# A change to a kernel

A Trainium2 kernel in raw Bass. Each change is traced through the code before it is run; then its result is given, and at the end why.

## The inputs

From the reference program:

~~~python
D_MODEL = 1024
BATCH = 1
SEQ = 256
DEPTH = 2
MEM_LEN = 256
EPS = 1e-6
N_EVEN = (DEPTH + 1) // 2
N_ODD = DEPTH // 2
MLSTM_HEADS = 4
MLSTM_DQK = 64
MLSTM_DV = 128
MLSTM_CHUNK = 64
GATE_SOFTCAP = 15.0
SB_HEADS = 4
SB_DH = 128
SB_BLOCK = 128
GDN_HEADS = 8
GDN_DK = 128
GDN_DV = 128
GDN_CONV = 4
GDN_CHUNK = 64
XA_HEADS = 4
XA_DH = D_MODEL // XA_HEADS
D_FF = 4 * D_MODEL
ML_QK = MLSTM_HEADS * MLSTM_DQK
ML_V = MLSTM_HEADS * MLSTM_DV
SB_W = SB_HEADS * SB_DH
AB_SIZES = (ML_QK, ML_QK, ML_V, ML_V, MLSTM_HEADS, MLSTM_HEADS, SB_W, SB_W, SB_W)
AB_IN = sum(AB_SIZES)
AB_OUT = ML_V + SB_W
GDN_QK = GDN_HEADS * GDN_DK
GDN_VW = GDN_HEADS * GDN_DV
GDN_CONV_CH = 2 * GDN_QK + GDN_VW
C_SIZES = (GDN_CONV_CH, GDN_VW, GDN_HEADS, GDN_HEADS)
C_IN = sum(C_SIZES)
HEAD_DIM = 64
ROPE_DIM = HEAD_DIM // 4
ROPE_THETA = 500000.0
N_FOX_HEADS = 8
N_DSA_HEADS = 8
N_MOBA_HEADS = D_MODEL // HEAD_DIM
DSA_KV_RANK = 128
DSA_NOPE_DIM = HEAD_DIM - ROPE_DIM
DSA_V_DIM = HEAD_DIM
def setup_inputs(seed=0):
    out = dict(first_inputs(seed))
    for name, value in second_inputs(seed + 1).items():
        if name != "x":
            out[name + "_2"] = value
    return out
def setup_inputs(seed=0):
    import zlib
    import numpy as np
    out = dict(_drawn_inputs(seed))
    spreads = {}
    factors = {'ab_b_i': 8.0,
     'ab_head_gain': 5.139,
     'c_head_gain': 6.787,
     'xa_norm': 8.0,
     'mem_norm': 8.0,
     'attn_norm_2': 5.035,
     'ffn_norm_2': 4.976,
     'final_norm_2': 2.839,
     'g_ckv_2': 8.0,
     'conv_b_2': 8.0}
    for name, (base, spread) in spreads.items():
        noise = np.random.default_rng([zlib.crc32(name.encode()), seed]).standard_normal(out[name].shape)
        drawn = base * np.exp(spread * noise) if base else spread * noise
        out[name] = jnp.asarray(drawn.astype(out[name].dtype))
    for name, factor in factors.items():
        out[name] = (out[name] * factor).astype(out[name].dtype)
    return out
~~~

## The kernel

This version passes the check below. Parts that the changes do not touch are left out, as marked.

~~~python
from contextlib import ExitStack
import numpy as np
import concourse.bass as bass
from concourse import mybir
F32 = mybir.dt.float32
F32R = mybir.dt.float32r
I32 = mybir.dt.int32
ACT = mybir.ActivationFunctionType
ALU = mybir.AluOpType
AX = mybir.AxisListType.X
P = 128
T = 256
TT = T // P
D = 1024
C = D // P
EPS = 1e-6
# ... lines 17 to 22 left out
BANKS = 4
ML_H, SB_H, GD_H, XA_H, FOX_H, DSA_H, IDX_H, MOBA_H = 4, 4, 8, 4, 8, 8, 4, 16
FF = 4096
FF2 = 2816
FF2_C = FF2 // P
TOPK = 64
# ... lines 29 to 52 left out
    at = 0
# ... lines 54 to 63 left out
    at = 0
# ... lines 65 to 73 left out
class Counts:
    def __init__(self, eng, sems):
        self.eng, self.sems, self.seen = eng, sems, {}
    def expect(self, name, n=1):
        self.seen[name] = self.seen.get(name, 0) + n
        return self.seen[name]
    def more(self, name, n=1):
        self.eng.wait_ge(self.sems(name), self.expect(name, n))
def build_program(nc, panels, consts_in, smalls_in, x_in, mem_in, pos_in, out):
    with ExitStack() as ctx:
        def sb(name, shape, dt=F32):
            return ctx.enter_context(nc.sbuf_tensor(name, shape, dt))
        sems = {}
        def sem(name):
            if name not in sems:
                sems[name] = ctx.enter_context(nc.semaphore(name))
            return sems[name]
        def sb_over(name, over, shape, dt, over_dt):
            with nc.sbuf_tensor(over, shape, over_dt) as other:
                pass
            return sb(name, shape, dt), other
        ring_hi = sb("ring_hi", [P, RING, PANEL * P], F32R)
        ring, ring_lo = sb_over("ring", "ring_lo", [P, RING, PANEL * P], F32, F32R)
        consts = sb("consts", [P, N_CONST])
        smalls = sb("smalls", [P, N_SMALL])
        xT = sb("xT", [P, C, T])
        x_hi = sb("x_hi", [P, C, T], F32R)
        x_lo = sb("x_lo", [P, C, T], F32R)
        memn = sb("memn", [P, C, T])
        sq = sb("sq", [P, C, T])
        scratch, mix_hi = sb_over("scratch", "mix_hi", [P, C, T], F32, F32R)
        mixT, mix_lo = sb_over("mixT", "mix_lo", [P, C, T], F32, F32R)
        WORK = 17208
        work, work_r = sb_over("work", "work_parts", [P, WORK], F32, F32R)
        rstd = sb("rstd", [P, 2, 2 * T])
# ... lines 109 to 114 stand in the diff
        def const(name, rows=P):
            at, n = CONSTS[name]
            return consts[0:rows, at:at + n]
        def small(name, rows=P):
            at, n = SMALLS[name]
            return smalls[0:rows, at:at + n]
        ident, tri, rot = const("ident"), const("tri"), const("rot")
        ones = const("ones")[:, 0:P]
        eps = const("eps")
# ... lines 124 to 132 left out
        def pair(ap):
            return ap.rearrange("p (a b) -> p a b", b=T)
# ... lines 135 to 177 left out
        ev = area(0, 17, T)
        EV_IQ, EV_IK, EV_KR, EV_CKV, EV_DQ, EV_FQ, EV_FK = 0, 2, 3, 4, 5, 9, 13
        fv, dv = (area(4352 + 1040 * i, 2 * 8, 65) for i in range(2))
        dk = area(6432, 4, T)
# ... lines 182 to 188 left out
        iw = area(13056, 2, 4)
        top8 = area(13064, 2, 8)
        rope_tmp = sq[:, 2:4, :]
        mo_q, mo_k, mo_v = area(0, 8, T), area(2048, 8, T), area(4096, 2 * 16, 65)
        mo_diag, mo_norm = area(6176, P), area(6176 + P, TT)
# ... lines 194 to 210 left out
        def _(sp):
            first = CONSTS["ident"][0]
            sp.dma_start(xT[:, :, :], x_in).then_inc(sem("stream_here"), 16)
# ... lines 214 to 220 left out
            sp.dma_start(memn[:, :, :], mem_in).then_inc(sem("memory_here"), 16)
# ... lines 222 to 229 left out
            sp.wait_ge(sem("renewed"), 2 * C)
            sp.dma_start(out, xT[:, :, :]).then_inc(sem("stored"), 16)
            sp.wait_ge(sem("stored"), 16)
        @block.gpsimd
        def _(pool):
# ... lines 235 to 248 left out
        norm_banks = []
        @block.tensor
        def _(pe):
            told = Counts(pe, sem)
            state = {"head": 0, "block": 0, "used": 0, "act": 0, "dve": 0}
            owner = {"act": [], "dve": []}
            def bank(who, freed_by):
                n = state[who]
                state[who] += 1
                if freed_by == "norm_used":
                    norm_banks.append(n)
                if n >= BANKS:
                    name, value = owner[who][n - BANKS]
                    pe.wait_ge(sem(name), value)
                owner[who].append((freed_by, told.expect(freed_by)))
                return (ps_act if who == "act" else ps_dve)[:, n % BANKS, :]
            def mm(o, lhsT, rhs, start, stop, full=None):
                ins = pe.matmul(o, lhsT, rhs, start=start, stop=stop, skip_group_check=True)
                mark(ins, full)
# ... lines 268 to 278 left out
            def project(who, freed_by, src, k_chunks, m_tiles, need=None, skip=(), then=None, after=None):
                for m0 in range(0, m_tiles, 2):
                    o = bank(who, freed_by)
                    for m in range(m0, m0 + 2):
                        half, k = o[:, (m - m0) * T:(m - m0 + 1) * T], 0
                        while k < k_chunks:
                            n, b0 = divmod(state["block"], PANEL)
                            s, blocks = n % RING, min(PANEL - b0, k_chunks - k)
                            state["block"] += blocks
                            if m in skip:
                                pe.wait_ge(sem("lo_made"), 2 * n + 2)
                                state["used"] += 1
                                k += blocks
                                continue
                            arriving = need and m == 0
                            if b0 == 0 and not arriving:
                                pe.wait_ge(sem("hi_made"), n + 1)
                            for i in range(2):
                                for b in range(b0, b0 + blocks):
                                    kk, cols = k + b - b0, slice(b * P, (b + 1) * P)
                                    last = kk == k_chunks - 1
                                    if i == 0:
                                        if arriving:
                                            need(kk)
                                            low_ready(n, b)
                                        mm(half, ring_hi[:, s, cols], src[0][:, kk, :], kk == 0, False)
                                        mm(half, ring_hi[:, s, cols], src[1][:, kk, :], False, False)
                                    if i == 1 and not arriving:
                                        low_ready(n, b)
                                    if i == (0 if arriving else 1):
                                        state["used"] += b == PANEL - 1
                                        full = last and (m == m0 + 1 or m + 1 in skip)
                                        mm(half, ring_lo[:, s, cols], src[0][:, kk, :], False, last,
                                           who if full else None)
                            k += blocks
                    if then and m0 == 0:
                        then()
                    if after:
                        after(m0 // 2)
# ... lines 318 to 337 left out
            def narrow(o, w, src, lo, hi, who=None):
                for k in range(C):
                    mm(o, w[:, k, lo:hi], src[:, k, :], k == 0, k == C - 1, who if k == C - 1 else None)
            def norm_sums(added=0):
                o = bank("act", "norm_used")
                chunks = ([0, 1] if added else []) + list(range(2 * added, C))
                for k in chunks:
                    if k == 0 and added:
                        told.more("squares_added")
                    elif k % 2 == 0:
                        told.more("squared")
                    mm(o[:, 0:T], ones, sq[:, k, :], k == 0, k == chunks[-1], "act" if k == chunks[-1] else None)
            def pairs_of(name):
                def need(k):
                    if k % 2 == 0:
                        told.more(name)
                return need
            x_parts, mix_parts = (x_hi, x_lo), (mix_hi, mix_lo)
# ... lines 356 to 371 left out
                        pe.wait_ge(sem("act_out"), at[h])
# ... lines 373 to 381 left out
            def attend(name, pairs, keys, values, bias=None):
                at = {}
                feats = told.seen.get("mix_lo", 0)
                for s in range(pairs + 4):
# ... lines 386 to 406 left out
                        pe.wait_ge(sem("act_out"), at[p])
# ... lines 408 to 415 left out
                    if s >= 4:
                        p = s - 4
                        pe.wait_ge(sem("head_scaled"), told.seen["head_scaled"] - min(1, pairs + 3 - s))
# ... lines 419 to 423 left out
            def out_project_chunks(feats):
                project("dve", "resid", mix_parts, C, 8, need=lambda k: pe.wait_ge(sem("mix_lo"), feats + k + 1))
# ... lines 426 to 428 left out
            def xa():
                project("dve", "xa_q", x_parts, C, 8, need=pairs_of("stream_parts"),
                        then=lambda: norm_sums(added=4))
                pe.wait_ge(sem("xa_q"), told.seen["xa_q"])
# ... lines 433 to 442 left out
            def mlp(l):
                hidden_from[f"w1_{l}"] = state["dve"] % BANKS
                project("dve", "hidden", x_parts, C, FF // P, need=pairs_of("stream_parts"),
                        then=lambda: norm_sums(added=4))
                at = told.seen["hidden"] - FF // P // 2
                project("dve", "resid", (h_hi, h_lo), FF // P, C,
                        need=lambda k: pe.wait_ge(sem("hidden"), at + k // 2 + 1) if k % 2 == 0 else None)
            def ffn(l):
                hidden_from[f"up{l}"] = state["dve"] % BANKS
                project("dve", "ff_hidden", x_parts, C, 2 * FF2_C, need=pairs_of("stream_parts"),
                        then=lambda: norm_sums(added=4))
                at = told.seen["ff_hidden"] - FF2_C
                project("dve", "resid", (f_hi, f_lo), FF2_C, C,
                        need=lambda k: pe.wait_ge(sem("ff_hidden"), at + k + 1))
# ... lines 457 to 507 left out
            pe.wait_ge(sem("act_out"), sb_at)
# ... lines 509 to 520 left out
            pe.wait_ge(sem("act_out"), told.seen["act_out"])
# ... lines 522 to 538 left out
            project("dve", "resid", mix_parts, C, 8,
                    need=lambda k: told.more("mix_parts", 3 if k == 0 else 1) if k in (0, 2) else None)
# ... lines 541 to 573 left out
            for half in range(2):
# ... lines 575 to 626 left out
                pe.wait_ge(sem("t_ready"), told.seen["t_ready"])
                at = {}
                for hh in range(HALF):
# ... lines 630 to 632 left out
                    at[hh] = told.seen["act_out"]
                for hh in range(HALF):
                    pe.wait_ge(sem("act_out"), at[hh])
                    o = bank("act", "act_out")
                    mm(o[:, 0:P], gd_kd[:, 2 * hh, :], gd_y[:, 2 * hh, :], True, True, "act")
                    at[hh] = told.seen["act_out"]
                for hh in range(HALF):
                    pe.wait_ge(sem("act_out"), at[hh])
# ... lines 641 to 643 left out
                    at[hh] = told.seen["act_out"]
                for hh in range(HALF):
                    h = half * HALF + hh
                    pe.wait_ge(sem("act_out"), at[hh])
# ... lines 648 to 651 left out
            def delta_norms(i):
                for g in {1: (0, 1), 2: (2, 3)}.get(i, ()):
                    pe.wait_ge(sem("osq"), osq_at + 2 * g + 2)
                    mm(bank("act", "norm_used"), ones, sq[:, 2 * g:2 * g + 2, :], True, True, "act")
            osq_at = told.seen["osq"] - GD_H
            memory_side(delta_norms)
# ... lines 658 to 681 stand in the diff
            pe.wait_ge(sem("roped"), told.seen["roped"])
            for t in range(TT):
                for i in range(2):
                    o = bank("act", "idx_relu")
                    r = slice(64 * i, 64 * i + 64)
                    for g in range(2):
                        mm(o[:, g * T:(g + 1) * T], ev[r, EV_IQ + g, t * P:(t + 1) * P], ev[r, EV_IK, :], True,
                           True, "act" if g else None)
            told.more("ckv")
            w_uk, w_uv = small("w_uk_2"), small("w_uv_2")
            for g0 in range(0, 4, 2):
                o = bank("dve", "dsa_keys")
                for j in range(2):
                    mm(o[:, j * T:(j + 1) * T], w_uk[:, (g0 + j) * P:(g0 + j + 1) * P], ckv_n, True, True,
# ... lines 696 to 703 stand in the diff
            told.more("gate_rows")
            def fox_bias(h, o):
                mm(o, sel_r[:, h * P:(h + 1) * P], spread_rows(rows_r), True, False)
            told.more("values_ones", 2)
            told.more("sel_ready")
            feats = attend("fox", FOX_H // 2,
                           lambda p, r: (ev[r, EV_FQ + p, :], ev[r, EV_FK + p, :]),
                           lambda h: [fv[:, k * 8 + h, :] for k in range(2)], bias=fox_bias)
            pe.wait_ge(sem("roped"), told.seen["roped"])
            pe.wait_ge(sem("dsa_keys"), told.seen["dsa_keys"])
            attend("dsa", DSA_H // 2,
                   lambda p, r: (ev[r, EV_DQ + p, :], dk[r, p, :]),
# ... lines 716 to 718 left out
            project("dve", "moba_qk", x_parts, C, 16, need=pairs_of("stream_parts"),
                    then=lambda: norm_sums(added=4))
            for n in range(8):
                rotate((mo_q if n < 4 else mo_k)[:, 2 * (n % 4):2 * (n % 4) + 2, :], n + 1, "moba_qk")
                if n % 2:
                    project_tokens("act", "act_out", x_parts, 1)
            pe.wait_ge(sem("roped"), told.seen["roped"])
            pe.wait_ge(sem("act_out"), told.seen["act_out"])
# ... lines 727 to 733 left out
        def _(act):
            told = Counts(act, sem)
            state = {"n": 0, "norm": 0, "split": 0}
            said, last = {}, []
            def tell(ins, name):
                said[name] = said.get(name, 0) + 1
                ins.then_inc(sem(name), 1)
                last[:] = [name]
            def settle():
                if last:
                    act.wait_ge(sem(last[0]), said[last[0]])
            def step(ins):
                tell(ins, "act_step")
                settle()
            def reach(stage, i=0):
                while state["split"] <= min(FIRST[stage] + i + LEAD, N_PANELS - 1):
                    n = state["split"]
                    state["split"] += 1
                    act.wait_ge(panel_here[n % RING], 16 * (n // RING + 1))
                    tell(act.activation(ring_hi[:, n % RING, :], ring[:, n % RING, :], ACT.Copy), "hi_made")
            def take():
                n = state["n"]
                state["n"] += 1
                settle()
                act.wait_ge(sem("act_full"), n + 1)
                return ps_act[:, n % BANKS, :]
            def copy_out(dst, scale=1.0, name="act_out", cols=2 * T, func=ACT.Copy):
                src = take()[:, 0:cols]
# ... lines 762 to 773 stand in the diff
                log_exp()
                o = take()
                r = rstd[0:rows, state["norm"] % 2, 0:cols]
                state["norm"] += 1
                step(act.activation(r, o[0:rows, 0:cols], ACT.Ln, bias=eps[0:rows, :], scale=mean))
                tell(act.activation(r, r, ACT.Exp, scale=-0.5), "rstd")
            def softmax_heads(heads, drain):
                for s in range(heads + 3):
                    if s < heads:
                        told.more("smax")
                        for t in range(2):
                            ins = act.activation(probs_sb[s % 3][:, t, :], scores_sb[s % 3][:, t, :], ACT.Exp,
                                                 bias=negmax[s % 3][:, t:t + 1], accum_out=rowsum[s % 3][:, t:t + 1])
                        tell(ins, "sexp")
                    if 2 <= s < heads + 2:
                        copy_out(probs_t[(s - 2) % 2], cols=2 * T)
                    if s >= 3:
                        drain(s - 3)
            def attend(pairs, chunk):
                for s in range(pairs + 4):
                    if s < pairs:
                        told.more("pair_max")
                        b = pair_scores[s % 3]
                        for n in range(4):
                            cols = P if n % 2 == 0 else T
                            ins = act.activation(b[:, n, 0:cols], b[:, n, 0:cols], ACT.Exp,
                                                 bias=pair_max[s % 3][:, 4 + n:5 + n])
                        tell(ins, "pair_exp")
                    if 2 <= s < pairs + 2:
                        for i in range(2):
# ... lines 804 to 811 stand in the diff
                step(act.activation(dst, dst, ACT.Exp, scale=-1.0))
                return act.activation(dst, dst, ACT.Ln, bias=1.0)
            def memory_side(l, start, stop):
                for p in range(start, stop):
                    reach(f"xk{l}", 2 * p + 1)
                    copy_out(xk[:, 2 * p:2 * p + 2, :], name="mem_keys")
                if stop == 4:
                    if l:
                        told.more("mixed", 2)
                    for p in range(4):
                        reach(f"xv{l}", 2 * p + 1)
                        copy_out(xv[:, :, p * T:(p + 1) * T], name="mem_values")
            def xa(l):
                reach(f"xq{l}", 1)
                rsqrt(T, 1.0 / D)
                reach(f"xo{l}")
                softmax_heads(XA_H, lambda h: copy_out(mixT[:, 2 * h:2 * h + 2, :], name="mix_out"))
                squares(f"xo{l}", C, 4)
            def hidden_bank():
                n = state["hidden"]
                state["hidden"] += 1
                return ps_dve[:, n % BANKS, :]
            def mlp(l):
                state["hidden"] = hidden_from[f"w1_{l}"]
                reach(f"w1_{l}", 1)
                rsqrt(T, 1.0 / D)
                for m in range(0, FF // P, 2):
                    reach(f"w1_{l}", m + 1)
                    o = hidden_bank()
                    told.more("relu")
# ... lines 842 to 848 stand in the diff
                rsqrt(T, 1.0 / D)
                for m in range(FF2_C):
                    reach(f"up{l}", 2 * m + 1)
# ... lines 852 to 855 left out
                    tell(act.activation(f_hi[:, m, :], u, ACT.Copy), "ff_hi")
                squares(f"down{l}", FF2_C, 3 if l else 4)
            log_exp()
            act.wait_ge(sem("stream_here"), 16)
            for c in range(0, C, 2):
                tell(act.activation(sq[:, c:c + 2, :], xT[:, c:c + 2, :], ACT.Square), "squared")
            reach("ab_in", -1)
            rsqrt(T, 1.0 / D)
            told.more("angles")
            act.activation(sinT[:, :], angle[:, 0, :], ACT.Sin)
            tell(act.activation(cosT[:, :], angle[:, 1, :], ACT.Sin), "tables")
# ... lines 867 to 869 left out
            for p, (dst, scale) in enumerate(drains):
                reach("ab_in", 2 * p + 1)
                copy_out(dst, scale=scale)
            reach("ab_in", 13)
# ... lines 874 to 883 left out
            drains = [(ml_q, {}), (ml_k, {"scale": 64 ** -0.5})]
            drains += [(ml_v[:, :, p * T:(p + 1) * T], {}) for p in range(2)]
            drains += [(ml_gate[:, 2 * p:2 * p + 2, :], {}) for p in range(2)]
            for s in range(SB_H + 2):
# ... lines 888 to 900 left out
                if s <= SB_H:
                    reach("ab_in", 15 + 2 * s)
                    copy_out(drains[s + 1][0], **drains[s + 1][1])
# ... lines 904 to 907 left out
            for h in range(ML_H):
                told.more("ml_d")
                for j in range(2):
                    ins = act.activation(ml_w[h % 2][:, j, :], ml_d[h % 2][:, j, :], ACT.Exp,
                                         bias=ab_cols[:, 4 * j + h:4 * j + h + 1])
# ... lines 913 to 958 left out
            for half in range(2):
                for s in range(HALF + 1):
                    if s < HALF:
                        h = half * HALF + s
                        told.more("gb")
                        for c in range(2):
                            act.activation(gd_dec[h % 2][:, c, :], gd_dec[h % 2][:, c, :], ACT.Exp,
                                           bias=gd_cols[:, 4 + c, h:h + 1])
                        act.activation(gd_eg[h % 2], gd_gb[h % 2][:, 0, P:T], ACT.Exp)
                        settle()
                        tell(act.activation(gd_kc[h % 2], gd_cols[:, 0, h:h + 1], ACT.Exp, scale=-1.0,
                                       bias=gd_gb[h % 2][:, 0, P - 1:P]), "decays")
# ... lines 971 to 980 left out
                for k in range(1, LEVELS):
                    for g in range(2):
                        y = gd_y[:, 4 * g:4 * g + 4, :]
                        act.activation(even(y, k), dense(take(), k), ACT.Copy)
                        tell(act.activation(odd(y, k), dense(const("ones"), k), ACT.Copy, scale=0.0), "y_ready")
# ... lines 986 to 988 left out
                log_exp()
                for hh in range(HALF):
                    o = take()
                    act.activation(gd_y[:, 2 * hh, :], o[:, 0:P], ACT.Copy)
                    tell(act.activation(gd_y[:, 2 * hh + 1, :], o[:, P:2 * P], ACT.Copy, scale=-1.0), "act_out")
                for j in range(2):
                    for hh in range(HALF):
                        copy_out(gd_b[:, 2 * hh + j, :], cols=P)
                for hh in range(HALF):
                    h = half * HALF + hh
                    o = take()
                    act.activation(qkv4[:, 2, h, :], o[:, 0:T], ACT.Copy)
                    tell(act.activation(sq[:, h, :], o[:, 0:T], ACT.Square), "osq")
            memory_side(1, 0, 2)
            for g in range(4):
# ... lines 1004 to 1006 left out
                    told.more("mixed")
                rsqrt(2 * T, 1.0 / P)
            memory_side(1, 3, 4)
# ... lines 1010 to 1021 stand in the diff
            tell(logs(r(2), r(1)), "gate_logs")
            reach("even_in", 1)
            copy_out(ev[:, 0:2, :])
# ... lines 1025 to 1033 stand in the diff
                copy_out(ev[:, EV_DQ + 2 * p:EV_DQ + 2 * p + 2, :], scale=0.125)
            reach("even_in", 10)
            for i in range(4):
                if i >= 2:
                    told.more("idx_used")
# ... lines 1039 to 1053 stand in the diff
            attend(DSA_H // 2, 4)
            squares("even_out", C, 4)
            ffn(0)
            reach("odd_in", 1)
            rsqrt(T, 1.0 / D)
            told.more("norm_columns", TT)
            for p in range(4):
                reach("odd_in", 2 * p + 17)
                o = pair(take())
# ... lines 1063 to 1069 stand in the diff
            squares("odd_out", C, 4)
            ffn(1)
            rsqrt(T, 1.0 / D)
        @block.vector
        def _(dve):
            told = Counts(dve, sem)
            state = {"n": 0, "norm": 0}
            said, last = {}, []
            def tell(ins, name):
                said[name] = said.get(name, 0) + 1
                ins.then_inc(sem(name), 1)
                last[:] = [name]
            def settle():
                if last:
                    dve.wait_ge(sem(last[0]), said[last[0]])
            def step(ins):
                tell(ins, "dve_step")
                settle()
            def take():
                n = state["n"]
                state["n"] += 1
                settle()
                dve.wait_ge(sem("dve_full"), n + 1)
                return ps_dve[:, n % BANKS, :]
            def factors(cols, mean=1.0 / D, rows=P, keep=None):
                n = norm_banks[state["norm"]]
                f = rstd[0:rows, state["norm"] % 2, 0:cols]
                m = ps_act[0:rows, n % BANKS, 0:cols]
                state["norm"] += 1
                settle()
                told.more("rstd")
                step(dve.scalar_tensor_tensor(m, m, EPS / mean, f, ALU.add, ALU.mult))
                step(dve.scalar_tensor_tensor(m, m, -0.5 * mean, f, ALU.mult, ALU.mult))
                keep = f if keep is None else keep
                tell(dve.scalar_tensor_tensor(keep, m, 1.5, f, ALU.add, ALU.mult), "norm_used")
                settle()
# ... lines 1106 to 1111 stand in the diff
                for c in range(C):
                    tell(dve.scalar_tensor_tensor(x[:, c, :], x[:, c, :], gain[:, c:c + 1], f, ALU.mult, ALU.mult),
                         name)
            def in_parts(hi, lo, x, cs, name):
                settle()
                step(dve.tensor_copy(hi[:, cs, :], x[:, cs, :]))
                tell(dve.tensor_tensor(lo[:, cs, :], x[:, cs, :], plain(hi[:, cs, :]), ALU.subtract), name)
            def norm(gain, x_free=None):
                f = factors(T)
                def whole(c0):
                    for c in range(c0, c0 + 2):
                        ins = dve.scalar_tensor_tensor(sq[:, c, :], xT[:, c, :], gain[:, c:c + 1], f, ALU.mult,
                                                       ALU.mult)
                    tell(ins, "dve_step")
                if x_free:
                    for c in range(0, C, 2):
                        whole(c)
                    told.more(*x_free)
                for c in range(0, C, 2):
                    if not x_free:
                        whole(c)
                    in_parts(x_hi, x_lo, sq, slice(c, c + 2), "normed")
            def residual(gain=None, add=0):
# ... lines 1135 to 1196 left out
            def softmax_heads(heads, mask):
                for s in range(heads + 1):
# ... lines 1199 to 1206 left out
                    if s:
                        h = s - 1
                        told.more("sexp")
                        step(dve.reciprocal(rowsum[h % 3][:, 2:4], rowsum[h % 3][:, 0:2]))
                        for t in range(2):
# ... lines 1212 to 1221 stand in the diff
            xa_gain, mlp_gain, ffn_gain = small("xa_norm"), small("mlp_norm"), small("ffn_norm_2")
            zero = const("zero")
            def xa(l):
                first = take()
                f = spread(factors(T), 2)
                for p in range(4):
                    o = pair(take() if p else first)
                    tell(dve.scalar_tensor_tensor(xq[:, 2 * p:2 * p + 2, :], o, (D // XA_H) ** -0.5, f, ALU.mult,
                                                  ALU.mult), "xa_q")
                softmax_heads(XA_H, pair(zero.broadcast_to((P, TT * T))))
                mix_parts([1, 1, 1, 1])
                residual(mlp_gain[:, l * C:(l + 1) * C], add=4)
            def mlp(l, gain=None):
                f = spread(factors(T), 2)
                assert state["n"] % BANKS == hidden_from[f"w1_{l}"]
                for m in range(0, FF // P, 2):
                    o = pair(take())
                    tell(dve.scalar_tensor_tensor(o, o, 0.0, f, ALU.max, ALU.mult), "relu")
                    cs = slice(m, m + 2)
                    told.more("hidden_hi")
                    tell(dve.tensor_tensor(h_lo[:, cs, :], o, plain(h_hi[:, cs, :]), ALU.subtract), "hidden")
                residual(gain, 4 if gain is not None else 3)
            def ffn(l, gain, add):
                f = spread(factors(T), 2)
                w = small("conv_w_2").rearrange("p (l m j) -> p l m j", l=2, j=3)[:, l]
                bias = small("conv_b_2")[:, l * FF2_C:(l + 1) * FF2_C]
# ... lines 1248 to 1285 left out
            norm(small("mix_norm")[:, 0:C])
# ... lines 1287 to 1289 left out
            dve.tensor_scalar(r(3), o[0:ML_H, 0:T], small("ab_b_i", ML_H), None, ALU.add)
            tell(dve.tensor_scalar(r(4), o[0:ML_H, T:2 * T], small("ab_b_f", ML_H), None, ALU.add), "gate_sums")
            told.more("gate_logs")
            one = const("ones", 8)
# ... lines 1294 to 1297 left out
            tell(dve.scalar_tensor_tensor(r(6), r(4), -1.0, r(1), ALU.mult, ALU.subtract), "gate_scans")
            def gained(name, n, gain):
                w = small(name).rearrange("p (k c) -> p k c", c=n)
                for k in range(C):
# ... lines 1302 to 1307 stand in the diff
                if s == 2:
                    memory_f = factors(T)
                if s < SB_H:
# ... lines 1311 to 1314 left out
                if s:
                    z = sb_z[(s - 1) % 2]
                    o = pair(take())
                    step(dve.tensor_tensor(z, z, o, ALU.subtract))
                    tell(dve.tensor_tensor(z, z, strict, ALU.add), "sb_arg")
            renorm(memn, small("mem_norm"), "memory_normed", memory_f)
            tell(dve.tensor_copy(ab_cols[:, 0:8], take()[:, 0:8]), "cols")
            causal_t = causal_mask("causal_t")
            def ml_rows(h):
                o = take()
                dve.scalar_tensor_tensor(ml_d[h % 2], spread(o[:, 0:T], 2), -1.0, causal_t, ALU.mult, ALU.add)
# ... lines 1326 to 1419 left out
            for half in range(2):
# ... lines 1421 to 1438 left out
                def cut(k, g):
                    settle()
                    tell(dve.tensor_tensor(gd_b[:, 4 * g:4 * g + 4, :], gd_at[:, 4 * g:4 * g + 4, :],
                                      spread(levels[:, k, :], 4), ALU.mult), "b_ready")
# ... lines 1443 to 1446 left out
                for g in range(2):
# ... lines 1448 to 1450 left out
                    dve.tensor_tensor(gd_tt[:, gs, :], spread(ident, 4), gd_b[:, gs, :], ALU.subtract)
                    tell(dve.tensor_tensor(gd_t[:, gs, :], spread(ident, 4), o, ALU.subtract), "t_ready")
# ... lines 1453 to 1461 left out
            told.more("gate_silu", 4)
            mix_heads(0)
            mix_heads(1)
# ... lines 1465 to 1477 stand in the diff
            step(dve.tensor_scalar(r(0), r(3), -1.0, None, ALU.mult))
            step(dve.memset(plain(rows_r), 0.0))
            step(dve.tensor_copy(rows_r[0:8, :], r(0)))
# ... lines 1481 to 1488 stand in the diff
            for i in range(4):
                told.more("idx_relu")
                t, first = divmod(i, 2)
                for ii in range(2):
                    ih = first + 2 * ii
                    rr = idx_r[i % 2][:, ii, :]
                    if ih == 0:
                        ins = dve.tensor_scalar(idx_acc[:, t, :], rr, iw[:, t, 0:1], None, ALU.mult)
                    else:
                        ins = dve.scalar_tensor_tensor(idx_acc[:, t, :], rr, iw[:, t, ih:ih + 1], idx_acc[:, t, :],
                                                       ALU.mult, ALU.add)
# ... lines 1500 to 1529 stand in the diff
                                              ALU.mult), "moba_qk")
            for n in range(8):
                rope((mo_q if n < 4 else mo_k)[:, 2 * (n % 4):2 * (n % 4) + 2, :])
            tell(dve.memset(mo_v[:, :, 64:65], 1.0), "values_ones")
# ... lines 1534 to 1536 left out
            renorm(xT, small("final_norm_2"), "renewed")
# ... lines 1538 to 1545 left out
def weight_stream(i):
    wi, e = i["ab_w_in"][0], i["w_in_even_2"][0]
    at = np.cumsum([0, 256, 256, 512, 512, 4, 4, 512, 512, 512])
    mq, mk, mv, mo, _, _, sq_, sk, sv = (wi[:, at[n]:at[n + 1]] for n in range(9))
    at = np.cumsum([0, 512, 512, 512, 8, 512, 128, 16, 256, 64, 4])
    fq, fk, fv, _, dq, ckv, kr, iq, ik, _ = (e[:, at[n]:at[n + 1]] for n in range(10))
    pad = np.zeros((D, 48), e.dtype)
# ... lines 1553 to 1572 left out
def small_operands(i):
    s = np.zeros((P, N_SMALL), i["x"].dtype)
    def put(name, a):
        at, n = SMALLS[name]
# ... lines 1577 to 1587 left out
    narrow = {"w_if": w[:, 1536:1544], "w_ba": i["c_w_in"][0][:, 4096:4112],
# ... lines 1589 to 1599 left out
        at, n = CONSTS[name]
# ... lines 1601 to 1652 left out
~~~

## The check

Each version is built for the chip and then run in the instruction-level simulator with its race detector on. The run must end, and the outputs must be finite and agree with the reference within bounds. A version can fail by a data race, a semaphore race, a deadlock, NaN or inf, wrong values, a read of memory that it has not written, or a refusal by the build. The simulator fills memory that was never written with NaN and refuses most reads of bytes that still belong to an earlier tile.

## Change 1, to the kernel above

~~~diff
--- before.py
+++ after.py
@@ -109,6 +109,8 @@
         cosT = sb("cosT", [P, T])
         sinT = sb("sinT", [P, T])
         stream_f = sb("stream_f", [P, T])
+        norm_col = sb("norm_col", [P, TT])
+        both_gain = sb("both_gain", [P, C])
         ps_act = ctx.enter_context(nc.psum_tensor("ps_act", [P, BANKS, 2 * T], F32))
         ps_dve = ctx.enter_context(nc.psum_tensor("ps_dve", [P, BANKS, 2 * T], F32))
         panel_here = [sem(f"panel_here{i}") for i in range(RING)]
@@ -658,24 +660,30 @@
             out_project()
             xa()
             mlp(1)
-            norm_sums(added=3)
-            norm_sums()
-            def gates_even():
+            def norms_and_gates_even():
+                o = bank("act", "norm_used")
+                told.more("squares_added")
+                for k in range(2):
+                    mm(o[:, 0:T], ones, sq[:, k, :], k == 0, k == 1)
+                for k in range(C):
+                    if k % 2 == 0:
+                        told.more("gained_squares")
+                    mm(o[:, T:2 * T], ones, memn[:, k, :], k == 0, k == C - 1, "act" if k == C - 1 else None)
+                told.more("w_fi_gained")
                 o = bank("dve", "gate_sums")
                 w_fi = small("w_fi").rearrange("p (k c) -> p k c", k=C)
-                narrow(o[0:FOX_H, 0:T], w_fi, sq, 0, 8)
+                narrow(o[0:FOX_H, 0:T], w_fi, xT, 0, 8)
                 for t in range(TT):
                     for k in range(C):
-                        mm(o[:, T + 4 * t:T + 4 * t + 4], sq[:, k, t * P:(t + 1) * P], w_fi[:, k, 8:12], k == 0,
+                        mm(o[:, T + 4 * t:T + 4 * t + 4], xT[:, k, t * P:(t + 1) * P], w_fi[:, k, 8:12], k == 0,
                            k == C - 1, "dve" if t and k == C - 1 else None)
-            project("act", "act_out", x_parts, C, 4, need=pairs_of("normed"), then=gates_even)
+            project("act", "act_out", x_parts, C, 4, need=pairs_of("stream_parts"), then=norms_and_gates_even)
             rope_from = told.seen["act_out"]
-            project("act", "act_out", x_parts, C, 2, skip=(1,))
-            ckv_at = told.seen["act_out"]
+            project("dve", "ckv_raw", x_parts, C, 2, skip=(1,))
             told.more("tables")
             rotate(ev[:, 0:2, :], rope_from)
             rotate(ev[:, 2:4, :], rope_from)
-            pe.wait_ge(sem("act_out"), ckv_at)
+            told.more("squared")
             mm(bank("act", "norm_used")[:, 0:T], ones, sq[:, 0, :], True, True, "act")
             project("act", "act_out", x_parts, C, 4)
             dq_at = told.seen["act_out"]
@@ -696,8 +704,9 @@
                        "dve" if j else None)
             for k in range(2):
                 mm(bank("act", "act_out"), ckv_n[:, k * P:(k + 1) * P], w_uv, True, True, "act")
-            project("act", "act_out", x_parts, C, 8)
+            project("dve", "fox_qk", x_parts, C, 8)
             project_tokens("act", "act_out", x_parts, 2)
+            pe.wait_ge(sem("fox_qk"), told.seen["fox_qk"])
             rotate(ev[:, EV_DQ:EV_DQ + 2, :], dq_at)
             rotate(ev[:, EV_DQ + 2:EV_DQ + 4, :], dq_at)
             pe.wait_ge(sem("act_out"), told.seen["act_out"])
@@ -762,12 +771,16 @@
                 if len(dst.shape) == 3:
                     src = src.rearrange("p (a b) -> p a b", b=dst.shape[2])
                 tell(act.activation(dst, src, func, scale=scale), name)
-            def squares(stage, k, added=0):
+            def squares(stage, k, added=0, gain=None):
                 for c in range(0, C, 2):
                     reach(stage, -(-(c + 2) * k // PANEL) - 1)
                     told.more("resid")
                     tell(act.activation(sq[:, c:c + 2, :], xT[:, c:c + 2, :], ACT.Square),
                          "to_add" if c < 2 * added else "squared")
+                    for i in (c, c + 1) if gain is not None else ():
+                        ins = act.activation(memn[:, i, :], xT[:, i, :], ACT.Square, scale=gain[:, i:i + 1])
+                    if gain is not None:
+                        tell(ins, "gained_squares")
             def log_exp():
                 act.preload_act_table_set("natural_log_exp_and_others")
             def rsqrt(cols, mean, rows=P):
@@ -804,8 +817,6 @@
                             copy_out(pair_pt[(s - 2) % 2][:, i, :], cols=T + P)
                     if s >= 4:
                         tell(act.activation(mix_hi[:, chunk + s - 4, :], take()[:, 0:T], ACT.Copy), "mix_hi")
-            def values_out(dst):
-                tell(act.activation(dst, take().rearrange("p (t h d) -> p t h d", t=2, d=64), ACT.Copy), "act_out")
             def logs(dst, src):
                 log_exp()
                 step(act.activation(dst, src, ACT.Abs))
@@ -842,7 +853,7 @@
                     settle()
                     step(act.activation(o, o, ACT.Square))
                     tell(act.activation(h_hi[:, m:m + 2, :], pair(o), ACT.Copy), "hidden_hi")
-                squares(f"w2_{l}", FF // P, 3 if l else 4)
+                squares(f"w2_{l}", FF // P, 4, small("final_norm") if l else None)
             def ffn(l):
                 state["hidden"] = hidden_from[f"up{l}"]
                 reach(f"up{l}", 1)
@@ -1010,12 +1021,15 @@
             squares("c_out", C, 4)
             xa(1)
             mlp(1)
-            reach("even_in")
-            rsqrt(T, 1.0 / D)
-            for c in range(0, C, 2):
-                told.more("renewed", 2)
-                tell(act.activation(sq[:, c:c + 2, :], xT[:, c:c + 2, :], ACT.Square), "squared")
-            rsqrt(T, 1.0 / D)
+            reach("even_in", 1)
+            log_exp()
+            o = take()
+            both = rstd[:, state["norm"] % 2, :]
+            state["norm"] += 1
+            act.activation(both[:, 0:T], o[:, 0:T], ACT.Ln, bias=eps, scale=1.0 / D)
+            told.more("norms_joined")
+            step(act.activation(both[:, T:2 * T], o[:, T:2 * T], ACT.Ln, scale=1.0 / D))
+            tell(act.activation(both, both, ACT.Exp, scale=-0.5), "rstd")
             r = lambda i: ev_rows[0:FOX_H, i, :]
             reach("even_in", 2)
             told.more("gate_sums")
@@ -1025,9 +1039,8 @@
             reach("even_in", 3)
             copy_out(ev[:, 2:4, :])
             reach("even_in", 5)
-            o = take()
-            act.activation(sq[:, 0, :], o[:, 0:T], ACT.Square)
-            tell(act.activation(ev[:, EV_CKV, :], o[:, 0:T], ACT.Copy), "act_out")
+            told.more("ckv_raw")
+            tell(act.activation(sq[:, 0, :], ev[:, EV_CKV, :], ACT.Square), "squared")
             rsqrt(T, 1.0 / P)
             for p in range(2):
                 reach("even_in", 2 * p + 7)
@@ -1039,15 +1052,16 @@
                 copy_out(idx_r[i % 2], name="idx_relu", func=ACT.Relu)
             for k in range(2):
                 copy_out(dv[:, 8 * k:8 * k + 8, 0:64])
-            for p in range(2):
-                reach("even_in", 2 * p + 11)
-                copy_out(ev[:, EV_FQ + 2 * p:EV_FQ + 2 * p + 2, :], scale=0.125)
-            for p in range(2):
-                reach("even_in", 2 * p + 15)
-                copy_out(ev[:, EV_FK + 2 * p:EV_FK + 2 * p + 2, :])
+            reach("even_in", 17)
+            told.more("norm_columns", TT)
             for p in range(2):
                 reach("even_in", 2 * p + 19)
-                values_out(fv[:, :, 0:64].rearrange("p (t h) d -> p t h d", t=2)[:, :, 4 * p:4 * p + 4, :])
+                o = pair(take())
+                for t in range(TT):
+                    ins = act.activation(fv[:, 8 * t + 4 * p:8 * t + 4 * p + 4, 0:64],
+                                         o[:, t, :].rearrange("p (h d) -> p h d", d=64), ACT.Copy,
+                                         scale=norm_col[:, t:t + 1])
+                tell(ins, "act_out")
             tell(act.activation(sel_r, const("sel"), ACT.Copy), "sel_ready")
             reach("even_out")
             attend(FOX_H // 2, 0)
@@ -1063,7 +1077,7 @@
                 for t in range(TT):
                     ins = act.activation(mo_v[:, 16 * t + 4 * p:16 * t + 4 * p + 4, 0:64],
                                          o[:, t, :].rearrange("p (h d) -> p h d", d=64), ACT.Copy,
-                                         scale=mo_norm[:, t:t + 1])
+                                         scale=norm_col[:, t:t + 1])
                 tell(ins, "act_out")
             reach("odd_out")
             attend(MOBA_H // 2, 0)
@@ -1106,6 +1120,11 @@
                 return keep
             def spread(ap, n):
                 return ap.rearrange("p (a b) -> p a b", a=1).broadcast_to((ap.shape[0], n, ap.shape[1]))
+            def norm_columns(f, diag):
+                for t in range(TT):
+                    tell(dve.tensor_tensor_reduce(diag, f[:, t * P:(t + 1) * P], ident, 1.0, 0.0, ALU.mult, ALU.add,
+                                                  norm_col[:, t:t + 1]), "norm_columns")
+                    settle()
             def renorm(x, gain, name, f=None):
                 if f is None:
                     f = factors(T)
@@ -1212,10 +1231,10 @@
                             ins = dve.tensor_scalar(probs_sb[h % 3][:, t, :], probs_sb[h % 3][:, t, :],
                                                     rowsum[h % 3][:, 2 + t:3 + t], None, ALU.mult)
                         tell(ins, "pnorm")
-            def rope(raw):
+            def rope(raw, cos=cosT[:, :], sin=sinT[:, :]):
                 o = pair(take())
-                dve.tensor_tensor(rope_tmp, o, spread(sinT[:, :], 2), ALU.mult)
-                step(dve.tensor_tensor(raw, raw, spread(cosT[:, :], 2), ALU.mult))
+                dve.tensor_tensor(rope_tmp, o, spread(sin, 2), ALU.mult)
+                step(dve.tensor_tensor(raw, raw, spread(cos, 2), ALU.mult))
                 tell(dve.tensor_tensor(raw, raw, rope_tmp, ALU.add), "roped")
             def causal_mask(name):
                 return pair(const(name))
@@ -1302,6 +1321,8 @@
                     ins = dve.tensor_scalar(w[:, k, :], w[:, k, :], gain[:, k:k + 1], None, ALU.mult)
                 tell(ins, name + "_gained")
             gained("w_ba", 16, small("mix_norm")[:, C:2 * C])
+            step(dve.tensor_tensor(both_gain[:, :], small("final_norm"), small("attn_norm_2")[:, 0:C], ALU.mult))
+            gained("w_fi", 12, both_gain[:, :])
             dve.wait_ge(sem("consts_here"), 16)
             strict, strict01 = causal_mask("strict_t"), causal_mask("strict01_t")
             for s in range(SB_H + 1):
@@ -1465,13 +1486,32 @@
             mix_parts([0, 0, 0, 0])
             residual(xa_gain[:, C:2 * C], add=4)
             xa(1)
-            mlp(1)
-            renorm(xT, small("final_norm"), "renewed")
-            norm(small("attn_norm_2")[:, 0:C])
+            mlp(1, both_gain[:, :])
+            n = norm_banks[state["norm"]]
+            F, both = stream_f[:, :], rstd[:, state["norm"] % 2, :]
+            state["norm"] += 1
+            m = ps_act[:, n % BANKS, :]
+            settle()
+            dve.wait_ge(sem("act_full"), n + 1)
+            step(dve.tensor_scalar(F, m[:, 0:T], EPS * D, None, ALU.add))
+            tell(dve.scalar_tensor_tensor(m[:, T:2 * T], F, EPS, m[:, T:2 * T], ALU.mult, ALU.add), "norms_joined")
+            told.more("rstd")
+            dve.scalar_tensor_tensor(m[:, 0:T], m[:, 0:T], EPS * D, both[:, 0:T], ALU.add, ALU.mult)
+            step(dve.tensor_tensor(m[:, T:2 * T], m[:, T:2 * T], both[:, T:2 * T], ALU.mult))
+            step(dve.scalar_tensor_tensor(m, m, -0.5 / D, both, ALU.mult, ALU.mult))
+            step(dve.scalar_tensor_tensor(F, m[:, T:2 * T], 1.5, both[:, T:2 * T], ALU.add, ALU.mult))
+            tell(dve.scalar_tensor_tensor(both[:, 0:T], m[:, 0:T], 1.5, both[:, 0:T], ALU.add, ALU.mult), "norm_used")
+            norm_columns(F, memn[:, 0, 0:P])
             r = lambda i: ev_rows[0:FOX_H, i, :]
             o = take()
-            dve.tensor_copy(iw, o[:, T:T + 8].rearrange("p (a b) -> p a b", b=4))
-            tell(dve.tensor_scalar(r(1), o[0:FOX_H, 0:T], small("b_fox_f_2", FOX_H), None, ALU.add), "gate_sums")
+            for t in range(TT):
+                dve.tensor_scalar(iw[:, t, :], o[:, T + 4 * t:T + 4 * t + 4], norm_col[:, t:t + 1], None, ALU.mult)
+            step(dve.tensor_tensor(r(1), o[0:FOX_H, 0:T], F[0:FOX_H, :], ALU.mult))
+            tell(dve.tensor_scalar(r(1), r(1), small("b_fox_f_2", FOX_H), None, ALU.add), "gate_sums")
+            cos_f, sin_f = sq[:, 4, :], sq[:, 5, :]
+            dve.tensor_tensor(cos_f, cosT[:, :], F, ALU.mult)
+            step(dve.tensor_tensor(sin_f, sinT[:, :], F, ALU.mult))
+            tell(dve.tensor_tensor(ev[:, EV_CKV, :], take()[:, 0:T], F, ALU.mult), "ckv_raw")
             told.more("gate_logs")
             step(log_sigmoid(r(1), r(2)))
             step(dve.tensor_tensor_scan(r(3), one, r(2), 0.0, ALU.mult, ALU.add))
@@ -1481,8 +1521,9 @@
             tell(dve.tensor_tensor(rows_r[32:40, :], r(0), plain(rows_r[0:8, :]), ALU.subtract), "gate_rows")
             for v in (fv, dv):
                 tell(dve.memset(v[:, :, 64:65], 1.0), "values_ones")
-            rope(ev[:, 0:2, :])
-            rope(ev[:, 2:4, :])
+            rope(ev[:, 0:2, :], cos_f, sin_f)
+            rope(ev[:, 2:4, :], cos_f, sin_f)
+            renorm(xT, small("final_norm"), "renewed", both[:, 0:T])
             f = factors(T, 1.0 / P)
             tell(dve.scalar_tensor_tensor(ckv_n, ev[:, EV_CKV, :], small("g_ckv_2"), f, ALU.mult, ALU.mult), "ckv")
             causal = causal_mask("causal")
@@ -1500,30 +1541,30 @@
                     step(ins)
                 dve.sem_inc(sem("idx_used"), 1)
             step(dve.scalar_tensor_tensor(idx_acc, idx_acc, 0.0625, causal, ALU.mult, ALU.add))
-            for _ in range(TOPK // 8):
+            for g in range(2):
+                tell(dve.tensor_tensor(dk[:, 2 * g:2 * g + 2, :], pair(take()), spread(ev[:, EV_KR, :], 2), ALU.add),
+                     "dsa_keys")
+            for i in range(TOPK // 8):
                 for t in range(TT):
                     ins = dve.max(top8[:, t, :], idx_acc[:, t, :])
                 step(ins)
                 for t in range(TT):
                     ins = dve.match_replace(idx_acc[:, t, :], top8[:, t, :], idx_acc[:, t, :], -3e38)
                 step(ins)
+                if i % 2:
+                    at = (EV_FQ if i < 4 else EV_FK) + 2 * (i // 2 % 2)
+                    tell(dve.scalar_tensor_tensor(ev[:, at:at + 2, :], pair(take()), 0.125 if i < 4 else 1.0,
+                                                  spread(F, 2), ALU.mult, ALU.mult), "fox_qk")
             step(dve.tensor_scalar(dsa_mask, idx_acc, -2e38, -BIG, ALU.is_gt, ALU.mult))
             step(dve.tensor_tensor(dsa_mask, dsa_mask, causal, ALU.add))
-            for g in range(2):
-                tell(dve.tensor_tensor(dk[:, 2 * g:2 * g + 2, :], pair(take()), spread(ev[:, EV_KR, :], 2), ALU.add),
-                     "dsa_keys")
-            rope(ev[:, EV_DQ:EV_DQ + 2, :])
-            rope(ev[:, EV_DQ + 2:EV_DQ + 4, :])
+            rope(ev[:, EV_DQ:EV_DQ + 2, :], cos_f, sin_f)
+            rope(ev[:, EV_DQ + 2:EV_DQ + 4, :], cos_f, sin_f)
             attend("fox", FOX_H // 2, causal, 0)
             attend("dsa", DSA_H // 2, dsa_mask, 4)
             residual(ffn_gain[:, 0:C], add=4)
             ffn(0, small("attn_norm_2")[:, C:2 * C], 4)
             f = factors(T)
-            for t in range(TT):
-                ins = dve.tensor_tensor_reduce(mo_diag, f[:, t * P:(t + 1) * P], ident, 1.0, 0.0, ALU.mult,
-                                               ALU.add, mo_norm[:, t:t + 1])
-                tell(ins, "norm_columns")
-                settle()
+            norm_columns(f, mo_diag)
             for n in range(8):
                 raw = (mo_q if n < 4 else mo_k)[:, 2 * (n % 4):2 * (n % 4) + 2, :]
                 tell(dve.scalar_tensor_tensor(raw, pair(take()), 0.125 if n < 4 else 1.0, spread(f, 2), ALU.mult,
~~~

### Trace

1. Hunks in order.
 - Allocations: `norm_col` [P,2] and `both_gain` [P,8] are added.
 - PE: two separate norm sums and `gates_even` become `norms_and_gates_even`, passed as `then` of the first even projection. That function uses one act bank (both sums) and one dve bank. ckv and the fox q/k projections move to dve banks.
 - ACT: `squares` can also write `memn`. `values_out` goes. `mlp(1)` adds all four pairs. The even-layer start takes one norm bank with two Ln and one Exp. ckv is squared from `ev`, fox values are scaled by `norm_col`, and `mo_norm` becomes `norm_col`.
 - DVE: `norm_columns`, `rope` with tables, and `w_fi` gained by `both_gain`. A joined Newton step uses `stream_f`, `rstd` and the act bank. ckv, fox q/k and the scaled ropes follow, and `renorm` is delayed.

2. Algebra of the joined norm. Let s1 = sum x² and s2 = sum (g·x)². The product of the two norms is rsqrt(s2/D + EPS·(s1/D + EPS)). `F = s1 + EPS*D`, then `m[T:2T] = F*EPS + s2`, and Ln takes `scale=1.0/D`. This equals the wanted quantity. The Newton step `(1.5 - 0.5/D*m*both²)*both` is also right, so the formula holds if ACT and DVE look at the same bank.

3. Squares in `mlp(1)`. `squares(..., 4, small("final_norm"))` tells `to_add` for c = 0, 2, 4, 6 and `gained_squares` four times. DVE `mlp(1, both_gain[:, :])` passes `residual(gain, 4)`. PE waits `squares_added` once and `gained_squares` at k = 0, 2, 4, 6. The four tells match the four waits. The later `told.more("squared")` for ckv meets ACT's single new `squared`, since the four removed tells went with the removed `norm_sums()` waits.

4. Does writing `memn` hit a live reader? The projections of `memory_side(1, ...)` precede `xa(1)`, and the attention that depends on them precedes `mlp(1)`. DVE's reuse `norm_columns(F, memn[:, 0, 0:P])` comes after its `act_full` wait at n + 1. The mark of that count sits on the last mm that reads `memn`, and matmuls complete in program order.

5. `w_fi`: `gained("w_fi", 12, both_gain[:, :])` runs early, after a `step` on `both_gain`. PE waits `w_fi_gained` once before `narrow`. xT is then multiplied raw, and F or `norm_col` is applied to the result. `renorm(xT, ...)` comes after `take()` of the gate bank, so PE has finished reading xT.

6. Order of act banks on PE. `project` begins each pair with `o = bank(who, freed_by)` and calls `then()` only after both tiles of m0 = 0. The call is `project("act", "act_out", x_parts, C, 4, need=..., then=norms_and_gates_even)`. Let B be the next act index.
 - m0 = 0: bank B, freed by `act_out`, filled with tiles 0 and 1; `act_full` reaches B+1.
 - `then()`: `bank("act", "norm_used")` gives B+1, `norm_banks` gets B+1; `act_full` reaches B+2.
 - m0 = 2: bank B+2 with tiles 2 and 3.
 The PE order is therefore projection, norm, projection.

7. Order of act banks on ACT. `take()` uses its own counter: `n = state["n"]`, waits `act_full` >= n+1, returns bank n % 4. After `mlp(1)` come `reach("even_in", 1)`, `log_exp()`, `o = take()`. This first take is n = B. Then `copy_out(ev[:, 0:2, :])` takes B+1, and `copy_out(ev[:, 2:4, :])` takes B+2. The ACT order is norm, copy, copy.

8. Could something before it absorb the shift? The projections in `xa` and `mlp` use `"dve"`, so their `then=lambda: norm_sums(added=4)` is the only act bank and no order question arises. `mlp(1)` ends with a dve projection and `squares`, neither of which takes an act bank. In the old code both `norm_sums` calls stood before the act projection, matching two `rsqrt` calls and then the copies. In the new code no take precedes the norm take, so ACT's `o` is the raw projection in bank B, while the sums lie in B+1.

9. Does this hang? ACT needs `act_full` B+1 and then `norms_joined`. DVE uses `norm_banks` = B+1, waits `act_full` B+2 and tells `norms_joined` with no ACT result needed. ACT then tells `rstd`, DVE tells `norm_used` and, after the gate bank, `gate_sums`. ACT goes on to `copy_out`. PE's reuse of bank B waits for the `act_out` told by that copy, and everything is released. No cycle is seen.

10. Does it race first? In step 9 ACT's Ln reads bank B while DVE works on bank B+1, so the two engines do not meet in one bank. ACT's later read of B+1 follows `gate_sums`, which DVE tells after `norm_used`. PE's bank B+5 write is queued behind B+4, which waits on the `act_out` told by that read. The exchange is ordered.

11. Values. `act.activation(both[:, 0:T], o[:, 0:T], ACT.Ln, bias=eps, scale=1.0 / D)` reads index-query projections of the stream, which have both signs. A value of, say, -3 gives Ln(-0.0029), which has no real result. The same holds for `o[:, T:2T]`. Exp keeps the NaN, and DVE's Newton step carries it into F and `both[:, 0:T]`. F feeds the gates, `iw`, ckv and the rope tables; `both` feeds `renorm(xT, ..., "renewed", both[:, 0:T])`, the residual stream itself. Even if Ln of a negative returned something finite, the factors would be unrelated to the norm, and `ev[:, 0:2]` would hold sums in place of queries.

12. Remaining places. dve order on PE is gates, ckv_raw, keys (two), fox_qk (four), then the rotates. The two `ev[:, 0:4]` rotates fall between ckv and the keys. DVE takes gates, ckv, rope, rope, keys, then four fox takes at i = 1, 3, 5, 7, then ropes, which agrees. `rstd` slots alternate, and the ckv norm uses the other slot than `both`, which `renorm` reads. Other uses of `stream_f` are left out. RING is left out, so no SBUF total can be formed; the two new tensors are 40 bytes per partition.

13. Weighing. The bank order mismatch between PE and ACT is certain on every schedule. It neither hangs nor races on the printed lines, and its first effect is a logarithm of negative projection values. The forecast is NaN, with plain wrong values as the less likely form.

Verdict before the run: it produces NaN or inf (chance of passing: 4 in 100).

### Result

The version produced NaN or inf.

~~~text
NonfiniteError: dt.float32@ps_act_set+1024:[[2048, 128], [1, 256]]_acted has 16379 nan elements, 49.9847412109375%
~~~

## Trying a fix

Steps 6, 7 and 11 found it. Offset 1024 is 2 x 512, so `ps_act` bank 2; 256 columns are `o[:, 0:T]`. The 16379 NaNs, 49.98%, fit Ln of signed projections. ACT must take the query bank before the norm bank, keeping PE's overlap.

~~~diff
--- before.py
+++ after.py
@@ -1023,10 +1023,11 @@
             mlp(1)
             reach("even_in", 1)
+            copy_out(ev[:, 0:2, :])
             log_exp()
             o = take()
             both = rstd[:, state["norm"] % 2, :]
             state["norm"] += 1
+            told.more("norms_joined")
             act.activation(both[:, 0:T], o[:, 0:T], ACT.Ln, bias=eps, scale=1.0 / D)
-            told.more("norms_joined")
             step(act.activation(both[:, T:2 * T], o[:, T:2 * T], ACT.Ln, scale=1.0 / D))
             tell(act.activation(both, both, ACT.Exp, scale=-0.5), "rstd")
@@ -1035,6 +1036,4 @@
             told.more("gate_sums")
             tell(logs(r(2), r(1)), "gate_logs")
-            reach("even_in", 1)
-            copy_out(ev[:, 0:2, :])
             reach("even_in", 3)
             copy_out(ev[:, 2:4, :])
~~~

ACT now takes query, norm, query, as PE fills them, and the `act_out` count is unchanged. With ACT and DVE now on one norm bank, the earlier `norms_joined` wait keeps their accesses apart; DVE needs nothing from ACT before that signal. The copy of raw queries needs no norm factor. Left-out uses of `stream_f` or of the work area could still hide a race, but the printed orders agree, so passing is likely. Chance of passing: 86 in 100.

The patched version passed the check.

The pass confirms that taking the query bank before the norm bank cures the fault; the patched version was not run on a chip. The earlier `norms_joined` wait was not tested alone, so its need is not proven by the run. It gives up the overlap of ACT's first Ln with DVE's `F` and join steps. PE's late `then` keeps its place. Only taking the norm bank earlier on PE would not mend it: `act_full` counts filled banks, so the sums would also have to be filled before the projection, as they were before the change. The words "query, norm, query" above are wrong in the last place: the third bank goes to `ev[:, 2:4, :]`, which is `EV_IK` and `EV_KR`, so it holds keys; the order of the banks is as stated.

## Why change 1 failed

Each side counts its own banks, and ACT's `n = state["n"]` carries no name of what a bank holds, so takes must follow the order in which PE fills them. The rule comes from the code. Before the change both `norm_sums` calls stood ahead of the act projection, which matched two `rsqrt` calls and then the copies.

With the right bank, ACT's first Ln and DVE's `step(dve.tensor_scalar(F, m[:, 0:T], ...))` could meet in it. The Trainium skill's PSUM page counts two engines in one bank × quadrant as a collision, reads against reads included. A chip would also take the logarithm of the wrong bank, so it is harmed too (not run).

The trace in hindsight. The forecast was right. Step 7 decided it, set against step 6, and step 11 gave the arithmetic. One side remark is false: step 11 says that `ev[:, 0:2]` would hold sums. ACT's copy of bank B+1 waits for `gate_sums`, which DVE tells after its Newton steps have overwritten `m` in that bank, so the copy would take Newton intermediates. The forecast does not rest on this. Step 3 also leaves out a fifth `squared` tell: the one for c = 6 in `mlp(1)` became `to_add`, and its wait went with `norm_sums(added=3)`, so the counts still balance.

The result settles step 11's doubt whether Ln of a negative turns out NaN, and no hang or race was reported first, in line with steps 9 and 10. Step 10 looked only at the wrong-bank case; the Ln against DVE's read in the shared bank, hidden by the mismatch, was not examined. Step 12 left the uses of `stream_f` and the SBUF total open because lines are left out; the patched version, which keeps both allocations, closes the space question for the build, and its pass showed no fault from `stream_f`.

To carry over. When a bank-taking block moves into a callback inside a projection, list the banks in the producer's order and in each consumer's `take()` order. Once they agree, check which two engines now touch the shared bank before the first wait between them.
